# A change to a kernel

A Trainium2 kernel in Tile. Each change is traced through the code before it is run; then its result is given, and at the end why.

## The inputs

From the reference program:

~~~python
D_MODEL = 1024
BATCH = 1
SEQ = 256
DEPTH = 2
CHUNK = 64
N_MIXERS = 2
N_CONV_LAYERS = (DEPTH + 1) // 2
N_RET_LAYERS = DEPTH // 2
CONV_WIDTH = 31
RET_HEADS = 4
RET_QK_DIM = D_MODEL
RET_V_DIM = 2 * D_MODEL
RET_HEAD_QK = RET_QK_DIM // RET_HEADS
RET_HEAD_V = RET_V_DIM // RET_HEADS
ROPE_BASE = 10000.0
N_GROUPS = 4
EXPERTS_PER_GROUP = 8
N_EXPERTS = N_GROUPS * EXPERTS_PER_GROUP
TOP_K_IN_GROUP = 2
EXPERT_FF = D_MODEL // 2
DEEPNORM_ALPHA = (2.0 * DEPTH) ** 0.25
DEEPNORM_BETA = (8.0 * DEPTH) ** -0.25
LN_EPS = 1e-5
kernel_name = "hybrid_conv_retention_hmoe_deepnorm"
_drawn_inputs = setup_inputs
def setup_inputs(seed: int = 0) -> dict:
    key = jax.random.key(seed)
    ks = jax.random.split(key, 26)
    D, F = D_MODEL, EXPERT_FF
    nrm = jax.random.normal
    f32 = jnp.float32
    x = nrm(ks[0], (BATCH, SEQ, D), f32)
    offset = jax.random.randint(ks[1], (BATCH, 1), 0, 4096, dtype=jnp.int32)
    positions = (offset + jnp.arange(SEQ, dtype=jnp.int32)[None, :]).astype(jnp.int32)
    Lc, Lr = N_CONV_LAYERS, N_RET_LAYERS
    return {
        "x": x,
        "positions": positions,
        "conv_w_pw1": nrm(ks[2], (Lc, D, 2 * D), f32) * D ** -0.5,
        "conv_b_pw1": nrm(ks[3], (Lc, 2 * D), f32) * 0.02,
        "conv_w_dw": nrm(ks[4], (Lc, CONV_WIDTH, D), f32) * CONV_WIDTH ** -0.5,
        "conv_b_dw": nrm(ks[5], (Lc, D), f32) * 0.02,
        "conv_ln_g": 1.0 + 0.05 * nrm(ks[6], (Lc, D), f32),
        "conv_ln_b": nrm(ks[7], (Lc, D), f32) * 0.02,
        "conv_w_pw2": nrm(ks[8], (Lc, D, D), f32) * D ** -0.5 * DEEPNORM_BETA,
        "conv_b_pw2": nrm(ks[9], (Lc, D), f32) * 0.02,
        "ret_w_qkvg": nrm(ks[10], (Lr, D, 2 * RET_QK_DIM + 2 * RET_V_DIM), f32) * D ** -0.5,
        "ret_gn_g": 1.0 + 0.05 * nrm(ks[11], (Lr, RET_V_DIM), f32),
        "ret_gn_b": nrm(ks[12], (Lr, RET_V_DIM), f32) * 0.02,
        "ret_w_o": nrm(ks[13], (Lr, RET_V_DIM, D), f32) * RET_V_DIM ** -0.5 * DEEPNORM_BETA,
        "ln1_g": 1.0 + 0.05 * nrm(ks[14], (DEPTH, D), f32),
        "ln1_b": nrm(ks[15], (DEPTH, D), f32) * 0.02,
        "ln2_g": 1.0 + 0.05 * nrm(ks[16], (DEPTH, D), f32),
        "ln2_b": nrm(ks[17], (DEPTH, D), f32) * 0.02,
        "moe_w_grp": nrm(ks[18], (DEPTH, D, N_GROUPS), f32) * D ** -0.5,
        "moe_b_grp": nrm(ks[19], (DEPTH, N_GROUPS), f32) * 0.01,
        "moe_w_route": nrm(ks[20], (DEPTH, D, N_EXPERTS), f32) * D ** -0.5,
        "moe_b_route": nrm(ks[21], (DEPTH, N_EXPERTS), f32) * 0.01,
        "moe_w_gate": nrm(ks[22], (DEPTH, N_EXPERTS, D, F), f32) * D ** -0.5,
        "moe_w_up": nrm(ks[23], (DEPTH, N_EXPERTS, D, F), f32) * D ** -0.5,
        "moe_w_down": nrm(ks[24], (DEPTH, N_EXPERTS, F, D), f32) * F ** -0.5 * DEEPNORM_BETA,
    }
def setup_inputs(seed=0):
    import zlib
    import numpy as np
    out = dict(_drawn_inputs(seed))
    spreads = {}
    factors = {'conv_b_pw1': 5.773,
     'conv_b_dw': 4.317,
     'conv_ln_g': 3.234,
     'conv_ln_b': 6.319,
     'conv_b_pw2': 3.246,
     'ret_gn_g': 4.44,
     'ret_gn_b': 8.0,
     'moe_b_grp': 8.0,
     'moe_b_route': 6.7}
    for name, (base, spread) in spreads.items():
        noise = np.random.default_rng([zlib.crc32(name.encode()), seed]).standard_normal(out[name].shape)
        drawn = base * np.exp(spread * noise) if base else spread * noise
        out[name] = __import__('jax').numpy.asarray(drawn.astype(out[name].dtype))
    for name, factor in factors.items():
        out[name] = (out[name] * factor).astype(out[name].dtype)
    return out
~~~

## The kernel

This version passes the check below. Parts that the changes do not touch are left out, as marked.

~~~python
import math
from collections import deque
from contextlib import ExitStack
import concourse.bass as bass
import concourse.tile as tile
from concourse import mybir
from concourse.masks import make_identity
from concourse._compat import with_exitstack
F32 = mybir.dt.float32
F32R = mybir.dt.float32r
BF = mybir.dt.bfloat16
I32 = mybir.dt.int32
AF = mybir.ActivationFunctionType
OP = mybir.AluOpType
AX = mybir.AxisListType
P = 128
D = 1024
T = 256
KT = 8
DEPTH = 2
NE = 32
FF = 512
CAP = 64
CW = 31
NH = 4
VD = 2048
ALPHA = (2.0 * DEPTH) ** 0.25
EPS = 1e-5
RING = 12
# ... lines 30 to 36 stand in the diff
YB = 2
TAPS_PE = [2, 2, 2, 2, 2, 2, 2, 14]
TAPS_POOL = [11, 12, 11, 8, 12, 11, 12, 7]
NCC = 262
GT = 5
DG = 2
RW = 2 * DEPTH * KT
GATED_AT = 12
DKN = 384
RET_ORDER = [4, 0, 1, 2, 3, 5, 6, 7, 8, 9, 10, 11]
class Weights:
    def __init__(self, nc, ringp, splitp, pieces):
        self.nc, self.ringp, self.splitp, self.pieces = nc, ringp, splitp, pieces
        self.loaded = 0
        self.tiles, self.parts = {}, {}
        self.order = [2 * i + j for i, (_, sp) in enumerate(pieces) if sp for j in range(2)]
        self.nsplit = 0
        self.nused = 0
        self.at = 0
        self.between = []
        self.stop = len(pieces)
    def load(self, n=1):
        for _ in range(n):
            if self.loaded == len(self.pieces):
                return
            src = self.pieces[self.loaded][0]
            t = self.ringp.tile([P, 2048], F32, tag="ring", name=f"w{self.loaded}")
            if isinstance(src, list):
                v = t.rearrange("p (g a b) -> p g a b", g=2, b=P)
                for g in range(2):
                    self.nc.sync.dma_start(v[:, g], src[g])
                    if self.between:
                        self.between.pop(0)()
            else:
                v = t.rearrange("p (a b) -> p a b", a=src.shape[1])
                self.nc.sync.dma_start(v, src)
            self.tiles[self.loaded] = v
            self.loaded += 1
    def ahead(self, n, pool=False):
        while self.nsplit - self.nused < n and self.nsplit < len(self.order):
            u = self.order[self.nsplit]
            i, j = divmod(u, 2)
            if i >= min(self.loaded, self.stop):
                return
            w = self.tiles[i][:, 2 * j:2 * j + 2]
            hi = self.splitp.tile([P, 2, 512], F32R, tag="hi", name=f"h{u}")
            lo = self.splitp.tile([P, 2, 512], F32R, tag="lo", name=f"l{u}")
            self.nc.scalar.activation(hi, w, AF.Copy)
            (self.nc.gpsimd if pool else self.nc.vector).tensor_tensor(lo, w, hi.bitcast(F32), op=OP.subtract)
            self.parts[u] = (hi, lo)
            self.nsplit += 1
            if j:
                self.tiles.pop(i)
                self.load()
    def half(self):
        u = self.order[self.nused]
        self.nused += 1
        self.at = u // 2 + 1
        return self.parts.pop(u)
    def take(self):
        i = self.at
        self.at += 1
        return self.tiles.pop(i)
# ... lines 100 to 103 left out
def trunk(ctx, tc, a, out):
    nc = tc.nc
    ET = mybir.EngineType
    V, S, G, PE = nc.vector, nc.scalar, nc.gpsimd, nc.tensor
    ctx.enter_context(tc.manual_schedule(engines={ET.PE, ET.Activation, ET.DVE, ET.Pool}))
    consts = ctx.enter_context(tc.tile_pool(name="consts", bufs=1))
    ringp = ctx.enter_context(tc.tile_pool(name="ring", bufs=RING))
    splitp = ctx.enter_context(tc.tile_pool(name="split", bufs=SPLIT))
    small = ctx.enter_context(tc.tile_pool(name="small", bufs=2))
    handp = ctx.enter_context(tc.tile_pool(name="hand", bufs=4))
    psum = ctx.enter_context(tc.tile_pool(name="psum", bufs=2, space=bass.MemoryType.PSUM))
    def acc1(name):
        return psum.tile([P, 512], F32, tag="acc", name=name, bufs=4)
    def hand(name, dt):
        return handp.tile([P, 4, T], dt, tag="hd", name=name)
    def sm1(name, dt=F32):
        return psum.tile([P, 512], dt, tag="sm", name=name, bufs=4)
    pieces = []
    pw1 = a["conv_w_pw1"][0].rearrange("(k p) f -> p k f", p=P)
    for c in range(KT):
        pieces.append(([pw1[:, :, g * D + c * P:g * D + c * P + P] for g in (1, 0)], False))
    pieces += col_pieces(a["conv_w_pw2"][0], [0, 1, 0, 1], [0, 0, 1, 1], True)
    plan = {}
    def planned(e, q, *steps):
        plan.setdefault((e, q), []).extend(steps)
# ... lines 129 to 160 stand in the diff
        wd = a["moe_w_down"][L].rearrange("e (p k) f -> e p k f", k=4)
# ... lines 162 to 169 stand in the diff
        return o
    pieces += moe_pieces(0)
    ends = [len(pieces)]
    pieces += col_pieces(a["ret_w_qkvg"][0], [c for c in RET_ORDER for _ in range(2)], [0, 1] * 12, True)
    pieces += col_pieces(a["ret_w_o"][0], [0, 1] * 4, [0, 0, 1, 1, 2, 2, 3, 3], True)
    pieces += moe_pieces(1)
    ends.append(len(pieces))
    W = Weights(nc, ringp, splitp, pieces)
    cur = consts.tile([P, 2, D], F32, name="cur")
    cstk = ExitStack()
    cp = cstk.enter_context(tc.tile_pool(name="conv", bufs=1))
    pt = cp.tile([P, KT, 36], F32, name="pt")
    S.dma_start(pt, a["conv_par"])
    xT = cp.tile([P, KT, T], F32, tag="xTt", name="xT")
    def load_x(q):
        nc.sync.dma_start(xT[:, 4 * q:4 * q + 4], a["xT"][:, 4 * q:4 * q + 4])
    load_x(0)
    W.between.append(lambda: load_x(1))
    W.load(3)
    for tt in range(2):
# ... lines 190 to 199 left out
    iota1 = cc[:, 1:257]
    slot = cc[:, 257:258]
    invf = cc[:, 258:259]
    part = cc[:, 259:260]
    W.load(RING - 3)
    onesb = consts.tile([P, P], BF, name="onesb")
    V.memset(onesb, 1.0)
    def warm(n, after=None):
        if not n:
            return
        ps = sm1("warm").rearrange("p (a b) -> p a b", a=4)
        if after is not None:
            PE.matmul(ps[:, 0, 0:1], onesf, after[:, 0:1], start=True, stop=True)
        for _ in range(n):
            PE.matmul(ps, onesb, onesb[:, None, :].to_broadcast([P, 4, P]), start=True, stop=True)
    warm(WARM[0])
    ident = consts.tile([P, P], F32, name="ident")
    make_identity(nc, ident)
    identb = consts.tile([P, P], BF, name="identb")
    G.tensor_copy(identb, ident)
# ... lines 220 to 230 left out
    def row_bcast(src, n):
        return bass.AP(tensor=src.tensor, offset=src.offset, ap=[[0, P], [1, n]])
    def spread_rows(L, o):
        for n in range(4):
            ps = sm1(f"row{L}{n}")
            for k in range(4):
                q = L * 2 * KT + n * 4 + k
                PE.matmul(ps[:, k * P:(k + 1) * P], ident[:RW, q:q + 1].to_broadcast([RW, P]), lnr, start=True, stop=True)
            S.activation(o[:, n * 512:(n + 1) * 512], ps, AF.Copy)
    def layer_stats(tt, halves, name):
# ... lines 241 to 246 left out
        S.activation(std, mv[:, 1:2], AF.Sqrt, bias=epsc)
        return mv, std
    def layer_norm(tt, halves, g, b, st):
        mv, std = st
        r = small.tile([P, 1], F32, tag="rst", name=f"r{tt}")
        for n in range(2):
            hs = slice(n * 512, (n + 1) * 512)
            V.scalar_tensor_tensor(cur[:, tt, hs], halves[n], mv[:, 0:1], g[n], op0=OP.subtract, op1=OP.mult)
            if n == 0:
                V.reciprocal(r, std)
        for n in range(2):
            hs = slice(n * 512, (n + 1) * 512)
            V.scalar_tensor_tensor(cur[:, tt, hs], cur[:, tt, hs], r, b[n], op0=OP.mult, op1=OP.add)
    def preload(f):
        t = small.tile([P, 1], F32, tag="pre", name="pre")
        S.activation(t, epsc, f)
    def transposes(tt, evac):
        v = cur[:, tt].rearrange("t (k p) -> t k p", p=P)
        for q in range(2):
            ps = sm1(f"tr{tt}{q}").rearrange("p (a b) -> p a b", a=4)
            for k in range(4):
                PE.transpose(ps[:, k], v[:, q * 4 + k], ident)
            evac(ps, tt, q)
    def rotary_tables():
        ra, rb = hand("rota", F32), hand("rotb", F32)
        pi = ra[:, 0:2].rearrange("p a t -> p (a t)").bitcast(I32).rearrange("p (t two) -> p t two", two=2)
        src = a["positions"][0]
        nc.gpsimd.dma_start(pi, bass.AP(tensor=src.tensor, offset=src.offset, ap=[[0, P], [1, T]]).bitcast(I32).rearrange("p (t two) -> p t two", two=2))
        ang = ra[:, 2]
        G.tensor_copy(ang, pi[:, :, 0])
        G.tensor_scalar(ang, ang, invf, None, op0=OP.mult)
# ... lines 278 to 289 left out
        def rnd(o, i, m):
            G.tensor_scalar(o, i, m, None, op0=OP.add)
            G.tensor_scalar(o, o, m, None, op0=OP.subtract)
        def sub(part, c):
            G.tensor_scalar(tmp, part, c, None, op0=OP.mult)
            G.tensor_tensor(ang, ang, tmp, op=OP.subtract)
        G.tensor_scalar(k, ang, 1.0 / two_pi, None, op0=OP.mult)
# ... lines 297 to 306 left out
        G.tensor_scalar(k, ang, 1.0 / two_pi, None, op0=OP.mult)
# ... lines 308 to 312 left out
        def finish():
            S.activation(sinT, ang, AF.Sin)
            S.activation(tmp, ang, AF.Abs)
            S.activation(cosT, tmp, AF.Sin, bias=hpi, scale=-1.0)
        return finish
    mark = {}
    def conv(front):
# ... lines 320 to 328 left out
        stat = sm1("stat")
# ... lines 330 to 334 left out
        def diags(c):
            n = TAPS_PE[c]
            dgs[c] = cp.tile([P, n, P], F32, tag=f"dg{n}", bufs=DG if n < 6 else 1, name=f"dg{c}")
            for k in range(n):
                if c < 4 or c == KT - 1:
                    V.tensor_scalar(dgs[c][:, k], ident, pt[:, c, k:k + 1], None, op0=OP.mult)
                else:
                    S.activation(dgs[c][:, k], ident, AF.Copy, scale=pt[:, c, k:k + 1])
        def pointwise(c):
            w = W.take()
            ps = sm1(f"pw1_{c}").rearrange("p (a b) -> p a b", a=2)
# ... lines 346 to 350 left out
            W.load()
            pws[c] = ps
        def sigmoid(c):
            sg = cp.tile([P, T], F32, tag="sg", name=f"sg{c}", bufs=2)
            S.activation(sg, pws[c][:, 1], AF.Sigmoid, bias=pt[:, c, 35:36])
            return sg
        def gated(c, sg):
            ps = pws.pop(c)
            V.scalar_tensor_tensor(h[:, c, CW - 1:], ps[:, 0], pt[:, c, 34:35], sg, op0=OP.add, op1=OP.mult)
        def pe_taps(c):
            sums[c] = (acc1(f"dwa{c}"), acc1(f"dwb{c}"))
# ... lines 362 to 365 left out
        def side_taps(c, lo, hi):
            for k in list(taps(c)[1])[lo:hi]:
                src, wk = tap(c, k)
                if c not in gps:
                    gps[c] = cp.tile([P, T], F32, tag="gp", name=f"gp{c}", bufs=2)
                    S.activation(gps[c], src, AF.Identity, bias=pt[:, c, 31:32], scale=wk)
                else:
                    t = cp.tile([P, T], F32, tag="gt", name=f"gt{c}_{k}", bufs=GT)
                    S.activation(t, src, AF.Copy, scale=wk)
                    G.tensor_tensor(gps[c], gps[c], t, op=OP.add)
        def main_taps(c, lo, hi):
            for i, k in list(enumerate(taps(c)[2]))[lo:hi]:
                src, wk = tap(c, k)
                o = sums[c][1 if i < 2 else 1 - i % 2][:, :T]
                if i:
                    V.scalar_tensor_tensor(o, src, wk, o, op0=OP.mult, op1=OP.add)
                elif c > 1:
                    V.scalar_tensor_tensor(o, src, wk, shift, op0=OP.mult, op1=OP.add)
                else:
                    V.tensor_scalar(o, src, wk, None, op0=OP.mult)
        def merge(c, part):
            V.tensor_tensor(cv[:, c], sums[c][1 - part][:, :T], cv[:, c] if part else gps[c], op=OP.add)
        def square(c):
            sqs[c] = cp.tile([P, T], F32, tag="sq", name=f"sq{c}", bufs=2)
            S.activation(sqs[c], cv[:, c], AF.Square)
        def stats(c):
            for tt in range(2):
                for i, src in enumerate((cv[:, c], sqs[c])):
                    at = tt * 2 + i
                    PE.matmul(stat[:, at:at + 1], src[:, tt * P:(tt + 1) * P], onesf[:, 0:1],
                              start=c == 0 and at == 0, stop=c == KT - 1, skip_group_check=True)
        def residual(tt):
            for n in range(2):
                PE.matmul(accs[tt][n], ident, cur[:, tt, n * 512:(n + 1) * 512], start=True, stop=False)
# ... lines 400 to 403 left out
        for c in range(KT):
# ... lines 405 to 412 left out
            if c == 1:
                ps = sm1("shiftp")
# ... lines 415 to 439 left out
        W.ahead(4, pool=True)
# ... lines 441 to 488 left out
    def norms(accs, lg, lb, name, front, ahead=2):
# ... lines 490 to 492 left out
        W.ahead(ahead, pool=True)
# ... lines 494 to 504 left out
    def project(sh, sl, nk, accs, before=None, fresh=None):
        def mm(w, kq, j, n, tts, ks):
            hi, lo = w
# ... lines 508 to 516 left out
        both = range(2)
# ... lines 518 to 576 left out
    def retention(front):
# ... lines 578 to 582 left out
        with tc.tile_pool(name="ret", bufs=1) as rp:
            for tt in range(2):
                G.tensor_scalar(cur[:, tt], cur[:, tt], ALPHA, None, op0=OP.mult)
            def t4(name, dt=F32):
                return rp.tile([P, 2, 512], dt, tag="t4", bufs=T4, name=name)
# ... lines 588 to 592 left out
            def load_gn(h):
                gns[h] = rp.tile([P, 2, 512], F32, tag="gn", name=f"gn{h}")
                hs = slice(h * 512, (h + 1) * 512)
                nc.sync.dma_start(gns[h][:, 0], row_bcast(a["ret_gn_g"][0, hs], 512))
                nc.sync.dma_start(gns[h][:, 1], row_bcast(a["ret_gn_b"][0, hs], 512))
            def qk_chunk(c):
                ps = [acc1(f"qk{c}{i}").rearrange("p (b t) -> p b t", b=2) for i in range(2)]
                for j in range(4):
                    hi, lo = W.half()
                    for k in range(2):
                        kt = j * 2 + k
                        for ct in range(4):
                            cs = slice(ct * P, (ct + 1) * P)
                            o = ps[ct // 2][:, ct % 2]
                            PE.matmul(o, hi[:, k, cs], xh(kt), start=kt == 0 and ct % 2 == 0, stop=False,
                                      skip_group_check=True)
                            PE.matmul(o, hi[:, k, cs], xl(kt), start=False, stop=False, skip_group_check=True)
                            PE.matmul(o, lo[:, k, cs], xh(kt), start=False, stop=kt == KT - 1, skip_group_check=True)
                    W.ahead(4)
                for i in range(2):
                    v, o = ps[i], qk[(c % 2) * 2 + i][:, c // 2 * 2:c // 2 * 2 + 2]
                    t1 = rp.tile([P, 2, T], F32, tag="on", bufs=2, name=f"ro{c}{i}")
                    V.tensor_tensor(o, v, cosT[:, None, :].to_broadcast([P, 2, T]), op=OP.mult)
                    V.tensor_tensor(t1, v, sinT[:, None, :].to_broadcast([P, 2, T]), op=OP.mult)
                    G.tensor_tensor(o[:, 0], o[:, 0], t1[:, 1], op=OP.subtract)
                    G.tensor_tensor(o[:, 1], o[:, 1], t1[:, 0], op=OP.add)
            def vg_half(ps, half):
                for j in range(2):
                    hi, lo = W.half()
                    for k in range(2):
                        kt = half * 4 + j * 2 + k
                        for tt in range(2):
                            ts = slice(tt * P, (tt + 1) * P)
                            PE.matmul(ps[tt], xh(kt)[:, ts], hi[:, k], start=kt == 0, stop=False)
                            PE.matmul(ps[tt], xh(kt)[:, ts], lo[:, k], start=False, stop=False)
                            PE.matmul(ps[tt], xl(kt)[:, ts], hi[:, k], start=False, stop=kt == KT - 1)
                    W.ahead(4)
            def scores(h):
                p = rp.tile([P, DKN], F32, tag="pT", name=f"pT{h}")
                ps = sm1(f"sc{h}")
# ... lines 633 to 637 left out
                V.tensor_tensor(p, ps[:, :DKN], dms[h], op=OP.mult)
# ... lines 639 to 641 left out
            def attend(h, p):
                gg[h] = t4(f"gg{h}")
                for it in range(2):
                    po = sm1(f"o{h}{it}")
# ... lines 646 to 653 left out
                    S.activation(std, mv[:, 1:2], AF.Sqrt, bias=epsc)
                    o = gg[h][:, it]
                    V.scalar_tensor_tensor(o, po, mv[:, 0:1], gns[h][:, 0], op0=OP.subtract, op1=OP.mult)
                    r = small.tile([P, 1], F32, tag="rst", name=f"or{h}{it}")
                    V.reciprocal(r, std)
                    V.scalar_tensor_tensor(o, o, r, gns[h][:, 1], op0=OP.mult, op1=OP.add)
                if h + 1 < NH:
                    load_gn(h + 1)
            def gate(h, ps):
                for tt in range(2):
                    sg = rp.tile([P, 512], F32, tag="on", bufs=2, name=f"sg{h}{tt}")
                    S.activation(sg, ps[tt], AF.Silu)
                    V.tensor_tensor(gg[h][:, tt], gg[h][:, tt], sg, op=OP.mult)
            def y_tiles(h):
                yh[h], yl[h] = [t4(f"y{p}{h}", F32R).rearrange("p a (b t) -> p (a b) t", t=T) for p in "hl"]
                for tt in range(2):
                    ps = sm1(f"yt{h}{tt}").rearrange("p (a b) -> p a b", a=4)
                    for k in range(4):
                        PE.transpose(ps[:, k], gg[h][:, tt, k * P:(k + 1) * P], ident)
                    ts = slice(tt * P, (tt + 1) * P)
                    S.activation(yh[h][:, :, ts], ps, AF.Copy)
# ... lines 675 to 678 left out
            for tt in range(2):
                S.activation(vv[0][:, tt], mark["v0"][tt], AF.Copy)
# ... lines 681 to 683 left out
            for c in range(5, 12):
                ps = [acc1(f"vg{c}{tt}") for tt in range(2)]
                vg_half(ps, 0)
                if 0 <= c - 6 < NH:
                    attend(c - 6, p.pop(c - 6))
# ... lines 689 to 693 left out
                if c < 8:
                    vv[c - 4] = t4(f"vv{c - 4}")
                    for tt in range(2):
                        S.activation(vv[c - 4][:, tt], ps[tt], AF.Copy)
# ... lines 698 to 702 left out
            accs = [[acc1(f"wo_{tt}{n}") for n in range(2)] for tt in range(2)]
            for n in range(2):
                PE.matmul(accs[1][n], ident, cur[:, 1, n * 512:(n + 1) * 512], start=True, stop=False)
# ... lines 706 to 710 left out
            for n in range(2):
                V.tensor_tensor(rows[n], accs[0][n], rows[n], op=OP.add)
            norms([rows, accs[1]], cut(lg), cut(lb), "lnr", front)
    def moe_front(L):
        xT = []
        def evac(ps, tt, q):
# ... lines 717 to 719 left out
            else:
                S.activation(o, ps, AF.Copy)
        def front(tt):
            if tt == 0:
                xT.extend(hand(f"xr{L}{q}", F32) for q in range(2))
                mark["lg"] = sm1("lg")[:, 0:72].rearrange("p (a b) -> p a b", a=2)
            lgp = mark["lg"]
            PE.matmul(lgp[:, tt], onesf[0:1, :], brt[0:1, L], start=True, stop=False, skip_group_check=True)
            transposes(tt, evac)
            ts = slice(tt * P, (tt + 1) * P)
            for kt in range(KT):
                PE.matmul(lgp[:, tt], xT[kt // 4][:, kt % 4, ts], wrt[:, L, kt], start=False, stop=kt == KT - 1,
                          skip_group_check=True)
        return front
    def moe(L, next_front):
        lgp = mark["lg"]
        with tc.tile_pool(name=f"moe{L}", bufs=1) as mp:
            x1h = mp.tile([P, 2, KT, P], F32R, tag="x1h", name="x1h")
            x1l = mp.tile([P, 2, KT, P], F32R, name="x1l")
            comb = mp.tile([P, 2, NE], F32, name="comb")
            posm = mp.tile([P, 2, NE], F32, name="posm")
            posT = mp.tile([NE, T], BF, name="posT")
            flag = mp.tile([1, 1], I32, name="flag")
            with tc.tile_pool(name=f"exp{L}", bufs=1) as ep:
                for tt in range(2):
                    v = cur[:, tt].rearrange("t (p k) -> t p k", k=KT)
                    hv = x1h[:, tt].rearrange("t k p -> t p k")
                    lv = x1l[:, tt].rearrange("t k p -> t p k")
                    S.activation(hv, v, AF.Copy)
                    G.tensor_tensor(lv, v, hv.bitcast(F32), op=OP.subtract)
                route(L, ep, lgp, comb, posm, posT, flag)
                fin = experts(L, mp, ep, x1h, x1l, comb, posm, posT, flag)
                norms([fin[0], fin[1]], *mark["ln2"], f"lnm{L}", next_front(), 4)
    def route(L, ep, lg, comb, posm, posT, flag):
        space = ep.tile([P, 1024], F32, tag="gl", name=f"route{L}")
# ... lines 755 to 761 left out
        def t2b():
            return words(NE).bitcast(BF).rearrange("p (a b) -> p a b", a=2)
        def bc(x, n):
            return x[:, :, None].to_broadcast([P, 2, n])
        def first_max(x, n, is_first=OP.is_equal):
# ... lines 767 to 770 left out
            V.tensor_tensor(eq, x, bc(m, n), op=OP.is_equal)
            V.scalar_tensor_tensor(eq, eq, -64.0, iota[:, None, :n].to_broadcast([P, 2, n]), op0=OP.mult, op1=OP.add)
# ... lines 773 to 779 left out
        V.scalar_tensor_tensor(me.rearrange("p t (g e) -> p t g e", g=4),
                               goh[:, :, :, None].to_broadcast([P, 2, 4, 8]), -1.0e30,
                               lg[:, :, 4:36].rearrange("p t (g e) -> p t g e", g=4), op0=OP.mult, op1=OP.add)
        gs = t2(4)
        V.tensor_tensor(gs, lg[:, :, 0:4], bc(gm, 4), op=OP.subtract)
        S.activation(gs, gs, AF.Exp)
        m1, oh1 = first_max(me, 32)
        V.scalar_tensor_tensor(me, oh1, -2.0e30, me, op0=OP.mult, op1=OP.add)
        m2, oh2 = first_max(me, 32)
        mb = t2b()
        V.tensor_tensor(mb, oh1, oh2, op=OP.add)
        mask = t2(32)
        V.tensor_tensor(mask, oh1, oh2, op=OP.add)
        pp = sm1("pos")[:, 0:64].rearrange("p (a b) -> p a b", a=2)
# ... lines 794 to 796 left out
        V.tensor_tensor(m2, m2, m1, op=OP.subtract)
        ex = t2(1)
        S.activation(ex, m2, AF.Exp)
        V.scalar_tensor_tensor(posm, pp, 1.0, mask, op0=OP.add, op1=OP.mult)
        def rest():
            pg = t2(1)
            V.tensor_reduce(pg, gs, op=OP.add, axis=AX.X)
            g1 = t2(1)
            V.scalar_tensor_tensor(g1, ex, 1.0, pg, op0=OP.add, op1=OP.mult)
            V.reciprocal(g1, g1)
            V.tensor_tensor(ex, ex, g1, op=OP.mult)
            V.tensor_tensor(oh1, oh1, bc(g1, 32), op=OP.mult)
            V.tensor_tensor(oh2, oh2, bc(ex, 32), op=OP.mult)
            V.tensor_tensor(comb, oh1, oh2, op=OP.add)
            posb = t2b()
            V.tensor_copy(posb, posm)
            over = t2b()
            V.tensor_scalar(over, posm, CAP + 1.0, None, op0=OP.is_ge)
            def turned():
                pt = sm1("posT", BF)
                for tt in range(2):
                    PE.transpose(pt[:NE, tt * P:(tt + 1) * P], posb[:, tt], identb)
                fp = sm1("flag")
                PE.matmul(fp[:1, 0:64], onesb[:, 0:1], over.rearrange("p a b -> p (a b)"), start=True, stop=True)
                V.tensor_copy(posT, pt[:NE, :T])
                ff = words(1)[:1]
                V.tensor_reduce(ff, fp[:1, 0:64], op=OP.add, axis=AX.X)
                V.tensor_copy(flag, ff)
# ... lines 825 to 886 stand in the diff
                gsl[pr] = ep.tile([P, 1], F32, tag="gsl", name=f"gsl{pr}", bufs=2)
                for j in range(2):
                    js = slice(j * CAP, (j + 1) * CAP)
                    V.tensor_copy(gsl[pr][js], gp[js, j:j + 1])
        def down(es, kt):
            pr = es[0] // 2
            if pr not in ys:
                ys[pr] = [acc1(f"y{pr}{n}") for n in range(2)]
            if kt % 2 == 0:
                for e in es:
                    wds[e] = W.take()
            for n in range(2):
                for e in es:
                    j = e % 2
                    PE.matmul(ys[pr][n][j * CAP:(j + 1) * CAP], hs[e][:, kt], wds[e][:, kt % 2, n * 512:(n + 1) * 512],
                              start=kt == 0, stop=kt == 3)
            if kt % 2:
                W.load(len(es))
        def places(pr):
            sp = sm1(f"sp{pr}")
            for j in range(2):
                e = 2 * pr + j
                PE.matmul(sp[j * CAP:(j + 1) * CAP, :T], identb[:NE, e:e + 1].to_broadcast([NE, CAP]), posT,
                          start=True, stop=True)
            s0[pr] = ep.tile([P, T], F32R, tag="s0", name=f"s0{pr}", bufs=2)
            V.tensor_scalar(s0[pr], sp[:, :T], slot, None, op0=OP.is_equal)
        def parts(pr):
            g = gsl[pr]
            yh, yl = [hand(f"y{p}{pr}", F32R).rearrange("p a t -> p (a t)").rearrange("p (n c) -> p n c", n=2) for p in "hl"]
            for n in range(2):
                S.activation(yh[:, n], ys[pr][n], AF.Copy, scale=g)
                V.scalar_tensor_tensor(yl[:, n], ys[pr][n], g, yh[:, n].bitcast(F32), op0=OP.mult, op1=OP.subtract)
            ys[pr] = (yh, yl)
        def scatter(pr, on=None):
            for tt in range(2):
                for n in range(2):
                    held = on and tt in on
                    ps = on[tt][n] if held else sm1(f"sc{pr}{tt}{n}")
                    for i in range(2):
                        PE.matmul(ps, s0[pr][:, tt * P:(tt + 1) * P], ys[pr][i][:, n], start=not held and i == 0,
                                  stop=i == 1 and (pr == NE // 2 - 1 or not held))
                    if not held:
                        o = halves(tt)[n]
                        V.tensor_tensor(o, ps, o, op=OP.add)
        def begin(tt):
            fin[tt] = [sm1(f"fin{tt}{n}") for n in range(2)]
            for n in range(2):
                PE.matmul(fin[tt][n], ident, halves(tt)[n], start=True, stop=False)
        def run(e, q):
            for what, *step in plan.get((e, q), ()):
                if what == "down":
                    down(*step)
                elif what == "turn":
                    turn(*step)
                elif what == "begin":
                    begin(*step)
                elif what == "parts":
                    places(*step)
                    parts(*step)
                else:
                    scatter(*step, fin)
        fin = {}
        W.stop = ends[L]
        one_hots(0)
# ... lines 951 to 992 stand in the diff
        W.stop = len(pieces)
        W.ahead(AH, pool=True)
        scatter(p, fin)
        rows = cut(rows)
        mark["ln2"] = rows[0:2], rows[2:4]
        return fin
    def overflow(L, x1h, x1l, comb, posm, big, mid, row, pair):
        wg = a["moe_w_gate"][L].rearrange("e (p k) f -> e p k f", k=KT)
        wu = a["moe_w_up"][L].rearrange("e (p k) f -> e p k f", k=KT)
        wd = a["moe_w_down"][L].rearrange("e (p k) f -> e p k f", k=4)
        x32 = [x1h.bitcast(F32), x1l.bitcast(F32)]
        with tc.For_i(0, NE) as e:
            es = bass.ds(e, 1)
            pe, ce = big[:, 1920:1922], big[:, 1922:1924]
            nc.vector.tensor_copy(pe, posm[:, :, es].rearrange("p a b -> p (a b)"))
            nc.vector.tensor_copy(ce, comb[:, :, es].rearrange("p a b -> p (a b)"))
            for r in range(1, T // CAP):
                o = big[:, 1536:1664].rearrange("p (a c) -> p a c", a=2)
                nc.vector.tensor_tensor(o, iota1[:, None, r * CAP:(r + 1) * CAP].to_broadcast([P, 2, CAP]),
                                        pe[:, :, None].to_broadcast([P, 2, CAP]), op=OP.is_equal)
                xg = big[:, 0:512].rearrange("p (k c) -> p k c", k=KT)
                ps = sm1(f"og{r}").rearrange("p (k c) -> p k c", k=KT)
                for kt in range(KT):
                    for i in range(4):
                        nc.tensor.matmul(ps[:, kt], x32[i // 2][:, i % 2, kt], o[:, i % 2], start=i == 0, stop=i == 3)
                nc.vector.tensor_copy(xg, ps)
                gp = sm1(f"ogs{r}")
                for tt in range(2):
                    nc.tensor.matmul(gp[:CAP, 0:1], o[:, tt], ce[:, tt:tt + 1], start=tt == 0, stop=tt == 1)
                g = big[:CAP, 1924:1925]
                nc.vector.tensor_copy(g, gp[:CAP, 0:1])
                pt = sm1(f"ot{r}")
                for tt in range(2):
                    nc.tensor.transpose(pt[:CAP, tt * P:(tt + 1) * P], o[:, tt], ident)
                s = row[:CAP]
                nc.vector.tensor_copy(s, pt[:CAP, :T])
                gu = pair
                for m, wsrc in enumerate((wg, wu)):
                    for kt in range(KT):
                        w = big[:, 512 + kt % 2 * 512:1024 + kt % 2 * 512]
                        nc.sync.dma_start(w, wsrc[es, :, kt, :].rearrange("o p f -> (o p) f"))
                        nc.tensor.matmul(gu[m][:CAP], xg[:, kt], w, start=kt == 0, stop=kt == KT - 1)
                sg = mid[0][:, 0:512]
                nc.scalar.activation(sg, gu[0][:CAP], AF.Silu)
                h = mid[0][:, 512:1024].rearrange("s (k p) -> s k p", k=4)
                nc.vector.scalar_tensor_tensor(h.rearrange("s k p -> s p k"), sg.rearrange("s (p k) -> s p k", k=4), g,
                                               gu[1][:CAP].rearrange("s (p k) -> s p k", k=4),
                                               op0=OP.mult, op1=OP.mult)
                pt = sm1(f"oh{r}")[:, 0:256].rearrange("p (k c) -> p k c", k=4)
                for k in range(4):
                    nc.tensor.transpose(pt[:, k], h[:, k], ident[:CAP, :CAP])
                ht = big[:, 1664:1920].rearrange("p (k c) -> p k c", k=4)
                nc.vector.tensor_copy(ht, pt)
                y = pair
                for n in range(2):
                    for kt in range(4):
                        w = big[:, 512 + kt % 2 * 512:1024 + kt % 2 * 512]
                        nc.sync.dma_start(w, wd[es, :, kt, n * 512:(n + 1) * 512].rearrange("o p f -> (o p) f"))
                        nc.tensor.matmul(y[n][:CAP], ht[:, kt], w, start=kt == 0, stop=kt == 3)
                ysb = mid[1].rearrange("s (n c) -> s n c", n=2)
                for n in range(2):
                    nc.vector.tensor_copy(ysb[:, n], y[n][:CAP])
                for tt in range(2):
                    for n in range(2):
                        ps = sm1(f"os{r}{tt}{n}")
                        nc.tensor.matmul(ps, s[:, tt * P:(tt + 1) * P], ysb[:, n], start=True, stop=True)
                        c = cur[:, tt, n * 512:(n + 1) * 512]
                        nc.vector.tensor_tensor(c, ps, c, op=OP.add)
    def out_front():
        def front(tt):
            for n in range(2):
                nc.sync.dma_start(out[0, tt * P:(tt + 1) * P, n * 512:(n + 1) * 512], halves(tt)[n])
        return front
    conv(moe_front(0))
    moe(0, ret_front)
    retention(moe_front(1))
    moe(1, out_front)
def _constants():
    import numpy as np
    cc = np.zeros((P, NCC), np.float32)
    cc[:, 0:257] = np.arange(257)[None, :]
    cc[:, 257] = np.arange(P) % CAP + 1
# ... lines 1075 to 1117 left out
~~~

## The check

Each version is built for the chip and then run in the instruction-level simulator with its race detector on. The run must end, and the outputs must be finite and agree with the reference within bounds. A version can fail by a data race, a semaphore race, a deadlock, NaN or inf, wrong values, a read of memory that it has not written, or a refusal by the build. The simulator fills memory that was never written with NaN and refuses most reads of bytes that still belong to an earlier tile. Tile gives a tile its slot at its first write; tiles of one tag take their slots in the order in which the code first writes them, while other ready work may be reordered; a deadlock over slots is found when the kernel is built.

## Change 1, to the kernel above

~~~diff
--- before.py
+++ after.py
@@ -30,7 +30,6 @@
 OVER_AT = 22
 T4 = 9
 SPLIT = 4
-PAIRED = 14
 AH = 2
 ROWS_AT = (29, 0)
 WARM = [11, 8, 8, 0, 2, 0, 2, 3]
@@ -129,32 +128,16 @@
     for p in range(NE // 2):
         e, both = 2 * p + 2, (2 * p, 2 * p + 1)
         planned(e - 1, 0, ("turn", e - 2))
-        if p < PAIRED:
-            planned(e, 1, ("turn", e - 1))
+        if p < NE // 2 - 1:
+            planned(e, 0, ("turn", e - 1))
             planned(e, 2, ("down", both, 0))
             planned(e, 3, ("down", both, 1))
-            if p < PAIRED - 1:
-                planned(e + 1, 0, ("down", both, 2))
-                planned(e + 1, 1, ("down", both, 3), ("parts", p))
-                planned(e + 2, 0, ("scatter", p))
-            else:
-                planned(e, 3, ("down", both, 2), ("down", both, 3))
-                planned(e + 1, 0, ("parts", p))
-                planned(e + 1, 2, ("scatter", p))
+            planned(e + 1, 0, ("down", both, 2))
+            planned(e + 1, 1, ("down", both, 3), ("parts", p))
+            planned(e + 2, 0, ("scatter", p))
         else:
-            if both[1] < NE - 1:
-                planned(e, 0, ("turn", e - 1))
-            for x in both:
-                if x < NE - 2:
-                    planned(x + 1, 1, ("down", (x,), 0))
-                    planned(x + 1, 2, ("down", (x,), 1))
-                    planned(x + 1, 3, ("down", (x,), 2))
-                    planned(*((x + 2, 0) if x % 2 == 0 else (x + 1, 3)), ("down", (x,), 3))
+            planned(e, 0, ("turn", e - 1), *[("down", both, k) for k in range(4)])
     planned(NE - 2, 3, ("begin", 0))
-    planned(NE - 1, 0, ("parts", NE // 2 - 2))
-    planned(NE - 1, 2, *[("down", (NE - 2,), k) for k in (0, 1)])
-    planned(NE - 1, 3, ("scatter", NE // 2 - 2), *[("down", (NE - 2,), k) for k in (2, 3)])
-    planned(NE, 0, *[("down", (NE - 1,), k) for k in range(4)])
     def moe_pieces(L):
         wg = a["moe_w_gate"][L].rearrange("e (p k) f -> e p k f", k=KT)
         wu = a["moe_w_up"][L].rearrange("e (p k) f -> e p k f", k=KT)
@@ -162,8 +145,8 @@
         o = []
         for e in range(NE + 1):
             for q in range(4):
-                if e < NE:
-                    o.append(((wg, wu)[q % 2][e, :, q // 2 * 4:q // 2 * 4 + 4, :], True))
+                if e < NE and q % 2 == 0:
+                    o += [(w[e, :, 2 * q:2 * q + 4, :], False) for w in (wg, wu)]
                 for step in plan.get((e, q), ()):
                     if step[0] == "down" and step[2] % 2 == 0:
                         o += [(wd[x, :, step[2]:step[2] + 2, :], False) for x in step[1]]
@@ -825,62 +808,55 @@
             return turned
         mark["rest"] = rest
     def experts(L, mp, ep, x1h, x1l, comb, posm, posT, flag):
-        xg, gsl, gls, hs, s0, ys, ohs, gus, wds = {}, {}, {}, {}, {}, {}, {}, {}, {}
-        def one_hots(pr):
-            o = ep.tile([P, 2, 2, CAP], F32R, tag="oh", name=f"oh{pr}", bufs=2)
-            V.tensor_tensor(o, iota1[:, None, None, :CAP].to_broadcast([P, 2, 2, CAP]),
-                            posm[:, :, 2 * pr:2 * pr + 2, None].to_broadcast([P, 2, 2, CAP]), op=OP.is_equal)
-            ohs[pr] = o
-        def gather(pr, qs=range(4)):
-            o = ohs[pr]
+        xg, gsl, gws, hs, s0, ys, ohs, gus, wds = {}, {}, {}, {}, {}, {}, {}, {}, {}
+        def one_hots(qd):
+            o = ep.tile([P, 2, 4, CAP], F32R, tag="oh", name=f"oh{qd}", bufs=2)
+            V.tensor_tensor(o, iota1[:, None, None, :CAP].to_broadcast([P, 2, 4, CAP]),
+                            posm[:, :, 4 * qd:4 * qd + 4, None].to_broadcast([P, 2, 4, CAP]), op=OP.is_equal)
+            ohs[qd] = o
+        def gather(qd, qs):
+            o = ohs[qd]
             if 0 in qs:
-                xg[pr] = ep.tile([P, KT, 2, 2 * CAP], F32R, tag="xg", name=f"xg{pr}", bufs=2)
-            x = xg[pr]
+                xg[qd] = [W.splitp.tile([P, 4, 4 * CAP], F32, tag=t, name=f"xg{t}{qd}") for t in ("hi", "lo")]
             for q in qs:
-                ps = sm1(f"gp{pr}{q}").rearrange("p (k e h c) -> p k e h c", k=2, e=2, h=2)
+                ps = sm1(f"gp{qd}{q}").rearrange("p (k s) -> p k s", k=2)
                 for k in range(2):
-                    for h, src in enumerate((x1h, x1l)):
-                        for tt in range(2):
-                            PE.matmul(ps[:, k, :, h], src[:, tt, q * 2 + k], o[:, tt], start=tt == 0, stop=tt == 1)
-                S.activation(x[:, q * 2:q * 2 + 2], ps.rearrange("p k e h c -> p k e (h c)"), AF.Copy)
+                    for i in range(4):
+                        src, tt = (x1h, x1l)[i // 2], i % 2
+                        PE.matmul(ps[:, k], src[:, tt, q * 2 + k], o[:, tt].rearrange("p e c -> p (e c)"),
+                                  start=i == 0, stop=i == 3)
+                S.activation(xg[qd][q // 2][:, q % 2 * 2:q % 2 * 2 + 2], ps, AF.Copy)
         def gate_up(e, i):
-            j, m = divmod(i, 2)
             if i == 0:
-                gus[e] = [acc1(f"gu{e}{m}") for m in range(2)]
-            for b in range(2):
-                hi, lo = W.half()
-                for k in range(2):
-                    kt = j * 4 + b * 2 + k
-                    l = xg[e // 2][:, kt, e % 2]
-                    PE.matmul(gus[e][m], l, hi[:, k], start=kt == 0, stop=False)
-                    PE.matmul(gus[e][m], l, lo[:, k], start=False, stop=kt == KT - 1)
-                if i < 3 or b == 0:
-                    W.ahead(4)
-        def hidden(e, m):
-            if m == 0:
-                gls[e] = ep.tile([CAP, 2, 512], F32, tag="gl", name=f"gl{e}")
-            gl = gls[e]
-            S.activation(gl[:, m], gus[e][m][CAP:P], AF.Copy)
-            V.tensor_tensor(gl[:, m], gus[e][m][0:CAP], gl[:, m], op=OP.add)
-            if m == 0:
-                return
-            gus.pop(e)
-            S.activation(gl[:, 0], gl[:, 0], AF.Silu)
-            hs[e] = ep.tile([CAP, 4, P], F32, tag="h", name=f"h{e}")
-            V.tensor_tensor(hs[e].rearrange("s k p -> s p k"), gl[:, 0].rearrange("s (p k) -> s p k", k=4),
-                            gl[:, 1].rearrange("s (p k) -> s p k", k=4), op=OP.mult)
-            W.ahead(4)
+                gus[e] = acc1(f"gu{e}")
+            if i % 2 == 0:
+                gws[e] = W.take(), W.take()
+            for k in range(2):
+                kt = i * 2 + k
+                l = xg[e // 4][kt // 4][:, kt % 4, e % 4 * CAP:(e % 4 + 1) * CAP]
+                for m, w in enumerate(gws[e]):
+                    PE.matmul(gus[e][m * CAP:(m + 1) * CAP], l, w[:, i % 2 * 2 + k], start=kt == 0, stop=kt == KT - 1)
+            if i % 2:
+                gws.pop(e)
+                W.load(2)
+        def hidden(e):
+            gu = gus.pop(e)
+            gl = ep.tile([P, 1024], F32, tag="gl", name=f"gl{e}")[CAP:, 0:512]
+            S.activation(gl, gu[:CAP], AF.Silu)
+            hs[e] = ep.tile([P, 4, P], F32, tag="h", name=f"h{e}")[CAP:]
+            V.tensor_tensor(hs[e].rearrange("s k p -> s p k"), gl.rearrange("s (p k) -> s p k", k=4),
+                            gu[CAP:].rearrange("s (p k) -> s p k", k=4), op=OP.mult)
         def turn(e):
             h = hs[e]
             ps = sm1(f"hT{e}")
             p = ps[:, 0:256].rearrange("p (k c) -> p k c", k=4)
             for k in range(4):
-                PE.transpose(p[:, k], h[:, k], ident[:CAP, :CAP])
+                PE.transpose(p[:, k], h[:, k], ident[CAP:, CAP:])
             if e % 2 == 0:
                 pr, gp = e // 2, ps[:, 256:258]
                 for tt in range(2):
-                    PE.matmul(gp, ohs[pr][:, tt].rearrange("p j c -> p (j c)").bitcast(F32), comb[:, tt, e:e + 2],
-                              start=tt == 0, stop=tt == 1)
+                    PE.matmul(gp, ohs[e // 4][:, tt, e % 4:e % 4 + 2].rearrange("p j c -> p (j c)").bitcast(F32),
+                              comb[:, tt, e:e + 2], start=tt == 0, stop=tt == 1)
             hs[e] = ep.tile([P, 4, CAP], F32, tag="h32", name=f"h32{e}", bufs=3)
             S.activation(hs[e], p, AF.Copy)
             if e % 2 == 0:
@@ -951,42 +927,38 @@
         warm(WARM[5])
         gather(0, range(2))
         turned = mark["rest"]()
-        one_hots(1)
         for e in range(NE):
-            p = e // 2
             if e == OVER_AT:
                 rv = nc.values_load(flag[0:1, 0:1], min_val=0, max_val=T * NE)
-                big = ep.tile([P, 2048], F32, tag="xg", name="ovx", bufs=2)
+                big = ringp.tile([P, 2048], F32, tag="ring", name=f"ovx{L}")
                 mid = [ep.tile([P, 1024], F32, tag="gl", name="ovgl")[:CAP], hand("ovy", F32).rearrange("p a t -> p (a t)")[:CAP]]
                 row = ep.tile([P, T], F32, tag="s0", name="ovs", bufs=2)
                 pair = [acc1(f"ov{n}") for n in range(2)]
                 with tc.If(rv > 0):
                     overflow(L, x1h, x1l, comb, posm, big, mid, row, pair)
-            for q in range(4):
-                gate_up(e, q)
-                if e == 0 and q == 0:
+            for i in range(4):
+                gate_up(e, i)
+                if e == 0 and i == 0:
+                    gather(0, range(2, 4))
                     turned()
                     for tt in range(2):
                         G.tensor_scalar(cur[:, tt], cur[:, tt], ALPHA, None, op0=OP.mult)
-                if q == 0 and e % 2 == 0 and 0 < e < NE - 2:
-                    one_hots(p + 1)
-                if e == 0 and q == 1:
-                    gather(0, range(2, 4))
-                if q > 1:
-                    hidden(e, q - 2)
-                run(e, q)
-                if (e, q) == ROWS_AT:
+                if i == 3:
+                    hidden(e)
+                run(e, i)
+                if e + 4 < NE and e % 4 == 1 and i == 0:
+                    one_hots(e // 4 + 1)
+                if e + 2 < NE and e % 4 == 2:
+                    gather(e // 4 + 1, [i])
+                if (e, i) == ROWS_AT:
                     rows = mp.tile([P, 2048], F32, tag="x1h", name=f"rows{L}")
                     spread_rows(L, rows)
-            if e % 2 == 0 and e + 2 < NE:
-                gather(p + 1)
             if L == 0 and e == 0:
                 mark["rot"] = rotary_tables()
             if L == 0 and e == 4:
                 mark["rot"]()
         p = NE // 2 - 1
         places(p)
-        turn(NE - 1)
         run(NE, 0)
         begin(1)
         parts(p)
~~~

### Trace

1. Hunks in order.
 - `PAIRED` is removed.
 - The plan is rewritten: turns, downs, parts and scatters per pair, with the last pair's four downs at (32, 0).
 - `moe_pieces` emits gate and up as unsplit pairs, `w[e, :, 2 * q:2 * q + 4, :]`, at q = 0 and 2.
 - `experts`: one-hots cover four experts. `xg` moves to `splitp` tags "hi"/"lo". `gate_up` takes raw ring weights, with one PSUM bank per expert. `hidden` and `turn` work on partitions 64 to 127.
 - The main loop reorders gathers and one-hots. `big` moves from `ep` tag "xg" to `ringp` tag "ring", and `turn(NE - 1)` moves into the plan.

2. Plan by hand.
 - p = 0, e = 2: `turn 0` at (1,0), `turn 1` and then nothing more at (2,0), down 0 at (2,2), down 1 at (2,3), down 2 at (3,0), down 3 and parts at (3,1), scatter at (4,0).
 - p = 10, e = 22: turn 21 at (22,0), downs at (22,2), (22,3), (23,0), (23,1).
 - p = 14: downs at (30,2) to (31,1), scatter at (32,0).
 - p = 15: turn 30 at (31,0), then turn 31 and four downs at (32,0).
 - `run(NE, 0)` executes turn 31, so the removed explicit call has its replacement.

3. Does the piece order equal the `take` order? For e, the pieces are gate and up (k 0:4), downs of (e,0) and (e,1), gate and up (k 4:8), downs of (e,2) and (e,3). The code takes two in `gate_up(e,0)`, runs steps 0 and 1, takes two in `gate_up(e,2)`, then runs 2 and 3. For two experts per down, both iterate `both` in order. At (32,0), down 0 takes 30 and 31, and down 2 takes the next two. `W.at` is 12 after the last pw2 half (8 pw1 plus 4 pw2 pieces), which is where `moe_pieces(0)` begins. The orders agree.

4. Does `W.ahead` misbehave now that MoE pieces are absent from `order`? In conv, after pw2 the next split piece is index 12 + 32·4 + 32·2 = 204, far past `loaded`, so `if i >= min(self.loaded, self.stop): return` stops it. In `experts`, the only call left is the final `W.ahead(AH, pool=True)`.

5. `xg` in split slots: [P, 4, 256] F32 is 4096 bytes, equal to [P, 2, 512] F32R. `gather(1, ...)` runs at e = 2 while quad 0 is read until e = 3, so two of `SPLIT = 4` slots are live per tag. Within a gather, `ps` is 2·256 = 512 fp32, one bank. The k = 0 group ends (`stop=i == 3`) before the k = 1 group's start flag clears bits, so nothing open is lost. At e = 0, `gate_up(0,0)` and `(0,1)` read kt 0 to 3, filled by `gather(0, range(2))`; kt 4 to 7 come from `gather(0, range(2, 4))` at (0,0).

6. Do gate and up disturb each other in one bank? Outputs are `gus[e][m * CAP:(m + 1) * CAP]`, partitions 0-63 and 64-127. The Trainium skill's PSUM page says a start clears has-written bits on the bank only for the quadrants written, and groups in different quadrants are independent. The two starts at kt = 0 therefore coexist.

7. `hidden` and `turn`. `S.activation(gl, gu[:CAP], AF.Silu)` reads PSUM 0-63 and writes SBUF 64-127. The product reads one PSUM operand `gu[CAP:]` and one SBUF operand, so the limit of one PSUM tensor input is kept. `PE.transpose(p[:, k], h[:, k], ident[CAP:, CAP:])` has both operands starting at 64, and the diagonal block is an identity. Tag "h" has one slot: `hs[21]` is read by turn 21 at (22,0), before `hidden(22)` at i = 3. This is consistent.

8. One-hots: `bufs=2`. `one_hots(2)` at (5,0) needs quad 0's slot, whose last reader is turn 2 at (3,0). The slice `e % 4:e % 4 + 2` for even e is 0:2 or 2:4, the right pair.

9. `big = ringp.tile([P, 2048], F32, tag="ring", ...)`: is a ring slot free when it is first written, at e = 22? Count the ring. `W.load(3)` plus `W.load(RING - 3)` makes 12 loaded with none consumed. Each pw1 take is followed by `W.load()`; each pw2 piece is popped with `self.load()`. In MoE, two takes at `gate_up(e,0)` are followed by `W.load(2)` at i = 1, likewise at i = 2 and 3, and downs take two at kt 0 and 2 and load two at kt 1 and 3. So loaded minus consumed returns to 12 whenever no take is half done.

10. Is anything half done at the start of e = 22? `gate_up(21,3)` has called `W.load(2)`. Pair 9 has e = 20: its last down is at (21,1), which loaded two. Pair 10's first down is at (22,2). Nothing is open. Consumed in MoE 0: 22·4 + 10·4 = 128, hence at = 140 and loaded = 152. The list is longer than 204 pieces, so `load` did not return early. Pieces 140 to 151 occupy all twelve slots of `bufs=RING`, each unread.

11. Who frees a slot? The first readers of pieces 140 and 141 are the matmuls of `gate_up(22, 0)`, with the release after `gate_up(22, 1)`. Those are traced after the block `with tc.If(rv > 0):`. The first write of `big` is inside it: `nc.vector.tensor_copy(pe, ...)` with `pe = big[:, 1920:1922]`. PE, DVE, Activation and Pool are under `tc.manual_schedule`, and the If is one discrete unit holding PE instructions too, so PE cannot run `gate_up(22, 0)` first. Whether the branch would be taken at run time does not matter to slot allocation.

12. Could `big` get its slot before pieces 150 and 151? Tiles of a tag are first written in code order, and those loads are traced in `gate_up(21, 3)`, earlier. Their slots come from pieces already consumed in e = 21, so they fill. `big` is the thirteenth live claimant for twelve slots: it waits for a release by a matmul ordered after the If, which contains `big`'s first write. That closes a cycle. The removed line used `ep` tag "xg" with two slots, one of them idle at e = 22; the ring has no such idle slot.

13. Do left-out lines bear on the count? Hidden conv lines could call `W.load` or `W.half`, but extra loads only fill the ring and the visible pairing keeps it at twelve. The remaining PSUM use is light: `pair` takes two of four "acc" banks, with `ys[9]` read out at (21,1) and `gus[21]` done.

14. Weighing. Piece order, PSUM quadrants, split slots and partition offsets all close. The ring slot of `big` does not: twelve unread weights fill it, and their readers stand behind the block that needs a thirteenth. This is met when the kernel is built, on every schedule, in layer 0. The forecast is a deadlock over slots, found by the build.

Verdict before the run: it deadlocks (chance of passing: 7 in 100).

### Result

The version deadlocked.

~~~text
DeadlockException: Deadlock detected!
Tile ovx0_2956 (needed by I-2962, BassTileConditionalBlock from kernel.py::937) is waiting for a slot of tag 'ring' of pool 'ring' (bufs=12); all of that tag's slots are held by w140_2842, w141_2844, w142_2860, w143_2862, w144_2872, w145_2874, w146_2903, w147_2905, w148_2911, w149_2913, w150_2934, w151_2936.
If the tiles on a line above must be live at the same time, raise bufs= for their tag or give some of them another tag.
  line 1086, in kernel: with tile.TileContext(nc) as tc:
~~~

## Trying a fix

Steps 9 to 12 found it: the message's twelve holders w140 to w151 are step 10's unread pieces, and ovx0 is the thirteenth claimant. A repair can give `big` storage outside the ring; `ep` qualifies, since dropping its "xg" slots freed more than 8192 bytes per partition.

~~~diff
--- before.py
+++ after.py
@@ -931,5 +931,5 @@
             if e == OVER_AT:
                 rv = nc.values_load(flag[0:1, 0:1], min_val=0, max_val=T * NE)
-                big = ringp.tile([P, 2048], F32, tag="ring", name=f"ovx{L}")
+                big = ep.tile([P, 2048], F32, tag="ovx", name=f"ovx{L}")
                 mid = [ep.tile([P, 1024], F32, tag="gl", name="ovgl")[:CAP], hand("ovy", F32).rearrange("p a t -> p (a t)")[:CAP]]
                 row = ep.tile([P, T], F32, tag="s0", name="ovs", bufs=2)
~~~

The tag "ovx" has one slot and no other tile, so `big` waits for no weight. Per partition, `ep` lost 16384 bytes of "xg", gained 2048 for wider one-hots and now gains 8192, so it stays 6144 below the old total. The other overflow tiles find slots: "hd" holds only pair 9's two parts beyond any rotary tiles, and "s0" holds one. A later fault hidden by the deadlock remains the main risk, though a modest one. Chance of passing: 86 in 100.

The patched version passed the check.

The pass confirms that a slot outside the ring ends the deadlock; the patched version was not run on a chip. The patch cures the fault for the check and leaves the unsplit weights and wider one-hots in place. It gives up 8192 bytes per partition that sharing the ring would have saved. Holding back one load of `W.load(2)` in `gate_up(21, 3)` until after the If is another place to mend, untried. The try's count of "hd" slots rests on left-out lines of `rotary_tables`: two rotary tiles still live beside pair 9's two parts would have filled its four slots. The pass shows that "ovy" found a slot.

## Why change 1 failed

The rule, given under "The check", is that a tile takes its slot at its first write, and that a deadlock over slots is found when the kernel is built. A tile first written inside a block therefore cannot wait for a slot that only readers ordered after that block release. Step 11 gives the reason why the readers here cannot be moved ahead of it.

Before the change, `big` was protected by `ep` tag "xg" with `bufs=2`: one of those two slots had no reader left at e = 22.

On a chip. The build stops while the instructions are being ordered, so no program exists and nothing reaches a chip.

The trace in hindsight. Steps 9 to 12 decided it: the count of unread pieces and the If placed ahead of their readers.

Step 13 argued from the visible pairing that unseen conv lines do not alter the ring count; the names in the message bear that out. The piece order, the split-slot `xg`, the two quadrant groups in one bank and the upper-partition `hidden` and `turn` (steps 3 to 8) were not run in the failing version. The patched version leaves them as they are, and it passes the simulator. Whether the overflow branch was entered in that run is not shown.

To carry over. When a scratch tile first written inside a conditional block is moved to another tag, count that tag's live tiles at that point: if a prefetch ring is full and its readers cannot run before the block, no slot can come free.
